# A change to a kernel

A Trainium2 kernel in raw Bass. Each change is traced through the code before it is run; then its result is given, and at the end why.

## The inputs

From the reference program:

~~~python
D_MODEL = 1024
BATCH = 1
SEQ = 256
DEPTH = 1
SSD_D_INNER = 1024
SSD_HEAD_DIM = 64
SSD_HEADS = SSD_D_INNER // SSD_HEAD_DIM
SSD_GROUPS = 2
SSD_STATE = 128
SSD_CONV = 4
SSD_CHUNK = 128
SSD_CONV_DIM = SSD_D_INNER + 2 * SSD_GROUPS * SSD_STATE
ATTN_HEAD_DIM = 128
ATTN_HEADS_PER_GROUP = 4
DILATED_GROUPS = ((128, 1), (512, 4), (2048, 16))
ATTN_HEADS = ATTN_HEADS_PER_GROUP * len(DILATED_GROUPS)
ATTN_WIDTH = ATTN_HEADS * ATTN_HEAD_DIM
ATTN_OUT_WIDTH = ATTN_HEADS_PER_GROUP * ATTN_HEAD_DIM
POOL_WINDOWS = (2, 4, 8, 16)
POOL_WIDTH = 1024
POOL_GROUP_WIDTH = POOL_WIDTH // len(POOL_WINDOWS)
N_BRANCHES = 3
D_FF = 4 * D_MODEL
EPS = 1e-6
IN_SIZES = (SSD_D_INNER, SSD_CONV_DIM, SSD_HEADS, ATTN_WIDTH, ATTN_WIDTH, ATTN_WIDTH, POOL_WIDTH, N_BRANCHES * D_MODEL)
IN_WIDTH = SSD_D_INNER + SSD_CONV_DIM + SSD_HEADS + 3 * ATTN_WIDTH + POOL_WIDTH + N_BRANCHES * D_MODEL
DEPTH_2 = 2
HEAD_DIM = 64
A_Q_HEADS = 8
A_KV_HEADS = 2
WINDOW = 128
N_BUCKETS = 32
def setup_inputs(seed=0):
    out = dict(first_inputs(seed))
    for name, value in second_inputs(seed + 1).items():
        if name != "x":
            out[name + "_2"] = value
    return out
def setup_inputs(seed=0):
    import zlib
    import numpy as np
    out = dict(_drawn_inputs(seed))
    spreads = {}
    factors = {'conv_b': 8.0,
     'd_skip': 6.009,
     'ssd_norm_w': 3.493,
     'q_norm_w': 7.292,
     'k_norm_w': 6.938,
     'pool_scale': 3.257,
     'rel_bias_2': 3.86,
     'norm_mix_w_2': 5.2,
     'norm_ffn_w_2': 6.277,
     'final_norm_w_2': 25.036,
     'attn_sinks_2': 48.611,
     'dn_norm_w_2': 8.0,
     'lru_conv_b_2': 39.894,
     'lru_gate_a_b_2': 200.0,
     'lru_gate_x_b_2': 64.0,
     'moe_router_b_2': 28.536}
    for name, (base, spread) in spreads.items():
        noise = np.random.default_rng([zlib.crc32(name.encode()), seed]).standard_normal(out[name].shape)
        drawn = base * np.exp(spread * noise) if base else spread * noise
        out[name] = jnp.asarray(drawn.astype(out[name].dtype))
    for name, factor in factors.items():
        out[name] = (out[name] * factor).astype(out[name].dtype)
    return out
~~~

## The kernel

This version passes the check below. Parts that the changes do not touch are left out, as marked.

~~~python
import math
from contextlib import ExitStack
import numpy as np
import concourse.bass as bass
from concourse import mybir
P = 128
F32 = mybir.dt.float32
F32R = mybir.dt.float32r
ACT = mybir.ActivationFunctionType
ALU = mybir.AluOpType
AX = mybir.AxisListType
D = 1024
S = 256
KT = D // P
TT = S // P
# ... lines 16 to 22 left out
F_EXPERT = 3584
EXPERTS = 8
ROUNDS = TT * EXPERTS
# ... lines 26 to 114 left out
        self.steps = 0
# ... lines 116 to 119 left out
        for pieces, kt, n, steps in chunks:
# ... lines 121 to 134 left out
def make_plan(w):
    plan = Plan()
# ... lines 137 to 142 left out
    def down(name, a, rows, steps=1):
# ... lines 144 to 176 left out
    gate, up = w["ffn_w_gate_2"][0], w["ffn_w_up_2"][0]
# ... lines 178 to 199 left out
class Lane:
    def __init__(self, eng, step):
        self.eng, self.step, self.count, self.last = eng, step, {}, None
    def __call__(self, ins, sem=None):
        sem = sem or self.step
        ins.then_inc(sem, 1)
        self.count[sem.name] = self.count.get(sem.name, 0) + 1
        self.last = (sem, self.count[sem.name])
    def settle(self):
        self.eng.wait_ge(*self.last)
# ... lines 210 to 212 left out
AS_, AP_, APT, AOT = 13312, 14848, 16384, 17920
PU, PP, PM = 4096, 6144, 8192
# ... lines 215 to 221 stand in the diff
DVB, DKBG, DKDEC = WRAW, WRAW + 1024, WRAW + 2048
DLQ, DDEC, DEGB = 10240, T5_OFF, WQ
# ... lines 224 to 230 left out
LH = LOUT
# ... lines 232 to 237 left out
OT_LOW, PM_LOW, YT_LOW, MIXT = (1152, 1408, 1664, 18944), 11776, SZ, SXX
# ... lines 239 to 243 left out
SLAB_PART = SLAB // 2
SUMS_AT = {2: 5, 4: 1}
def build(nc, w, consts_dram, const_at, out, scratch):
    with ExitStack() as ctx:
        def sb(name, *shape):
            return ctx.enter_context(nc.sbuf_tensor(name, [P, *shape], F32))
        sems = {}
        def sem(name):
            if name not in sems:
                sems[name] = ctx.enter_context(nc.semaphore(name))
            return sems[name]
# ... lines 255 to 258 left out
        gain = sb("gain", D)
# ... lines 260 to 264 left out
        small = sb("small", 640)
        rounds = ctx.enter_context(nc.sbuf_tensor("rounds", [P, 3 + 2 * TT], mybir.dt.int32))
        slot_of = sb("slot_of", TT, ROUNDS + 1)
        h_low = ctx.enter_context(nc.sbuf_tensor("h_low", [P, KT, S], F32R))
        with ExitStack() as early:
            part_high = early.enter_context(nc.sbuf_tensor("part_high", [P, HIGHS, PART], F32R))
            slab, ada, arena_t, ring, hT = (
                early.enter_context(nc.sbuf_tensor(name, [P, *shape], F32))
# ... lines 273 to 275 left out
        with ExitStack() as rounded:
            _, arena_split, ring_low, h_high = (
                rounded.enter_context(nc.sbuf_tensor(name, [P, *shape], F32R))
# ... lines 279 to 283 left out
        AR = alloc_views(arena_split)
        def split_sb(name, *shape):
            return ctx.enter_context(nc.sbuf_tensor(name, [P, *shape], F32R))
# ... lines 287 to 289 left out
        hidden_hl = split_sb("hidden_hl", 2, F_EXPERT // P, P)
        h_split = h_high, h_low
        assert 5 * HALF + 2 * (KT + F_EXPERT // P) * P <= HIGHS * PART + 2 * SLAB + XN
        ps = ctx.enter_context(nc.psum_tensor("ps", [P, 8, 512], F32))
        A = alloc_views(arena_t)
        slab_a = A(SLAB_AT, 3, 2 * D)
        slab_b = slab[:].rearrange("p a n -> p (a n)").rearrange("p (a n) -> p a n", n=D)
        TABLES = {"pool": ("pool_first0", "dist00", POOL_AT), "dist": ("dist00", "bucket_line", DIST_AT)}
        def con(name):
            o, n = const_at[name]
            return consts[:, o:o + n]
        def table(name):
            first, _, at = TABLES[name[:4]]
            o, n = const_at[name]
            return arena_t[:, at + o - const_at[first][0]:at + o - const_at[first][0] + n]
        def split_views(q):
            chunk, k0, k1 = plan.parts[q]
# ... lines 307 to 316 left out
        plan = make_plan(w)
# ... lines 318 to 323 left out
        ssd_ident16, ssd_causal16 = (arena_t[:, SMASK + 64 * i:SMASK + 64 * i + 64].bitcast(mybir.dt.bfloat16)
                                     for i in range(2))
        ident16, causal16 = (arena_t[:, DMASK + 64 * i:DMASK + 64 * i + 64].bitcast(mybir.dt.bfloat16) for i in range(2))
        OPERAND_READY = {name: i + 1 for i, name in enumerate((
            "line_lhs", "dtA", "xs_taken", "ssd_inputs", "yoff_out", "y_normed0", "y_normed1", "mix_done0", "mix_done1",
            "dn_g", "beta_decay", "kb"))}
        PRODUCT_DONE = {name: i + 1 for i, name in enumerate((
            "acum_mm", "xs_turned", "cb_mm", "state_mm", "yoff_mm", "y_turned0", "y_turned1",
            "mix_turned0", "mix_turned1", "dn_gc", "dn_beta", "dn_gcb", *(f"lru_{x_}{g}" for x_ in "ax" for g in range(4))))}
        def cd_tiles(x_, k0, k1):
            off = ((LR if k0 < KT else LOUT) + k0 * S) if x_ == 0 else (LX + k0 * S if k0 < KT else LOW_SC + (k0 - KT) * S)
            return AR(off, (k1 - k0) * S)
        def cd_tile(x_, k):
            return cd_tiles(x_, k, k + 1)
# ... lines 338 to 343 left out
        lin_done = sem("lin_done")
# ... lines 345 to 348 left out
        out_written = sem("out_written")
# ... lines 350 to 352 left out
        GU = F_EXPERT // 512
        E_CHUNKS = 3 * GU
        E_STEPS = 2 * E_CHUNKS
        def half_of(m):
            return landing(m), w_high[:, m % 3, :], w_low[:, m % 2, :]
# ... lines 358 to 360 left out
        def landing(m):
            p = half_at(m)
            if p == 2 * RING:
                return hT[:].rearrange("p k s -> p (k s)")
# ... lines 365 to 371 stand in the diff
        def _(sp):
            for t in range(TT):
                sp.dma_start(x[:, t, :], w["x"][0, t * P:(t + 1) * P, :]).then_inc(x_in, 16)
            sp.dma_start(consts[:, 0:n_early], consts_dram[:, 0:n_early]).then_inc(sem("consts_in"), 16)
            o, n = const_at["bucket_line"]
            sp.dma_start(A(BUCKET_AT, n)[0:33, :], consts_dram[0:33, o:o + n]).then_inc(sem("bias_in"), 16)
            sp.dma_start(A(REL_AT, 8)[0:32, :], w["rel_bias_2"]).then_inc(sem("bias_in"), 16)
# ... lines 379 to 385 left out
            for i, (pieces, kt, n, _) in enumerate(plan.chunks):
# ... lines 387 to 390 left out
                if i == 2 * RING + 1:
                    sp.dma_start(consts[:, n_early:n_const], consts_dram[:, n_early:n_const]).then_inc(rows_in, 16)
                    for name in SPREAD:
                        sp.dma_start(spr(name), w[name].broadcast_to([P, SPREAD[name][1]])).then_inc(rows_in, 16)
                    sp.dma_start(router[:], w["moe_router_w_2"][0].rearrange("(k p) e -> p k e", p=P)
                                 ).then_inc(rows_in, 16)
                if i == plan.stage["ffn"][0] + RING:
                    for at, name in ((LRU_A, "lru_gate_a_w_2"), (LRU_X, "lru_gate_x_w_2")):
                        sp.dma_start(A(at, KT, P), w[name][0].rearrange("n i j -> i n j")).then_inc(sem("tables_in"), 16)
                for name, stage in (("dist", "v"), ("pool", "pool_mix")):
                    if i == plan.stage[stage][0]:
                        first, end, at = TABLES[name]
                        a, b = const_at[first][0], const_at[end][0]
# ... lines 404 to 410 stand in the diff
                    sp.wait_ge(lin_done, lin0("ff2") + 8)
                    sp.dma_start(A(T5_OFF, 8, 256), skew).then_inc(sem("bias_in"), 16)
                for off, src in pieces:
                    m = src.shape[1] * src.shape[2]
                    dst = ring[:, i % RING, off:off + m].rearrange("p (k n) -> p k n", n=src.shape[2])
                    sp.dma_start(dst, src).then_inc(w_landed[i % RING], 16)
            down_rows = moe_down.rearrange("e f d -> (e f) d")
            def expert_half(e, m):
                if m < 4 * GU:
# ... lines 420 to 428 left out
                    sp.wait_ge(sem("low_ready"), e * E_STEPS + (before * E_STEPS + m - HALVES + 1))
# ... lines 430 to 434 left out
            sp.wait_ge(sem("routed"), 1)
            expert_half(0, 2 * RING)
            expert_weights(0, 0, HALVES)
            with sp.Fori(1, EXPERTS) as e:
                expert_weights(0, e)
            sp.wait_ge(sem("vector2"), 6)
            more = sp.value_load(rounds[0:1, 1:2], min_val=0, max_val=EXPERTS)
            with sp.If(more > 0):
                with sp.Fori(0, EXPERTS) as e:
# ... lines 444 to 452 stand in the diff
            uses[i % RING] += len(pieces)
# ... lines 454 to 459 left out
        def _(pool):
            first = ada_w[0].rearrange("(p k) n -> p k n", p=P)
# ... lines 462 to 497 left out
                    pool.wait_ge(sem("operand_ready"), OPERAND_READY["beta_decay"])
# ... lines 499 to 508 left out
            four = slice(0, 4)
            pool.wait_ge(sem("gathered_ready"), 1)
            nc.gpsimd.tensor_copy(tokens_hl[:, 0, four], A(EG, KT, P)[:, four]).then_inc(sem("tokens_high"), 1)
            pool.wait_ge(sem("tokens_high"), 1)
            nc.gpsimd.tensor_tensor(tokens_hl[:, 1, four], A(EG, KT, P)[:, four], tokens_hl[:, 0, four].bitcast(F32),
                                    ALU.subtract).then_inc(sem("tokens_low"), 1)
# ... lines 515 to 531 stand in the diff
                i = plan.stage[name][0] + c
                pieces, kt, n, _ = plan.chunks[i]
# ... lines 534 to 549 left out
            def parts_of(name, c):
                i = plan.stage[name][0] + c
                n = plan.chunks[i][2]
                for q in plan.parts_of[i]:
                    _, k0, k1 = plan.parts[q]
                    _, high, low = split_views(q)
# ... lines 556 to 581 left out
            def token_part(name, c, i, outs, terms=TERMS):
                chunk = plan.stage[name][0] + c
                q = plan.parts_of[chunk][i]
                _, k0, k1 = plan.parts[q]
# ... lines 586 to 715 left out
            pe.wait_ge(sem("operand_ready"), OPERAND_READY["line_lhs"])
# ... lines 717 to 857 left out
            pe.wait_ge(sem("operand_ready"), OPERAND_READY["dtA"])
            pe.matmul(ps[:, 5, 0:32], con("until"), small[:, 32:64], start=True, stop=True)
            pe.matmul(ps[:, 5, 32:48], con("after"), dtA[:, 0, :], start=True, stop=True).then_inc(sem("product_done"), 1)
# ... lines 861 to 885 left out
                pe.wait_ge(sem("operand_ready"), OPERAND_READY[f"y_normed{t}"])
# ... lines 887 to 889 left out
                mm.then_inc(sem("product_done"), 1)
# ... lines 891 to 899 left out
            mm.then_inc(sem("product_done"), 1)
# ... lines 901 to 908 left out
            mm.then_inc(sem("product_done"), 1)
            token_part("z", 0, 3, z0)
            pe.wait_ge(sem("operand_ready"), OPERAND_READY["xs_taken"])
            token_part("z", 1, 0, z1)
            pe.wait_ge(sem("operand_ready"), OPERAND_READY["ssd_inputs"])
# ... lines 914 to 917 left out
            mm.then_inc(sem("product_done"), 1)
# ... lines 919 to 925 left out
            mm.then_inc(sem("product_done"), 1)
# ... lines 927 to 936 left out
                        pe.wait_ge(sem("operand_ready"), OPERAND_READY["yoff_out"])
# ... lines 938 to 949 left out
                pe.wait_ge(sem("operand_ready"), OPERAND_READY[f"mix_done{t}"])
# ... lines 951 to 953 left out
                mm.then_inc(sem("product_done"), 1)
# ... lines 955 to 1057 left out
            pe.wait_ge(sem("operand_ready"), OPERAND_READY["dn_g"])
# ... lines 1059 to 1081 left out
                mm.then_inc(sem("product_done"), 1)
# ... lines 1083 to 1116 left out
            pe.wait_ge(sem("act_params"), 4)
# ... lines 1118 to 1122 left out
            pe.wait_ge(sem("operand_ready"), OPERAND_READY["kb"])
# ... lines 1124 to 1273 left out
                        pe.wait_ge(sem("vector2"), 1 + g // 2)
# ... lines 1275 to 1278 left out
                    mm.then_inc(sem("product_done"), 1)
            for c in range(7):
# ... lines 1281 to 1288 left out
                name, first = (("cd_xy", 0), ("cd_y", 3), ("cd_sc", 4))[(c >= 3) + (c >= 4)]
# ... lines 1290 to 1305 left out
            pe.wait_ge(sem("vector2"), 4)
# ... lines 1307 to 1336 left out
            gather(sem("gathered"))
            pe.wait_ge(sem("vector2"), 6)
# ... lines 1339 to 1344 stand in the diff
                    for h, bank in enumerate(banks):
                        for k in range(k_tiles):
                            for x_ in range(2):
                                pe.matmul(ps[:, bank, :], acts[:, x_, k0 + k, :], high[:, k, h * 512:(h + 1) * 512],
                                          start=(start and k + x_ == 0), stop=False)
                    pe.wait_ge(sem("low_ready"), i * E_STEPS + (m + 1))
                    for h, bank in enumerate(banks):
                        for k in range(k_tiles):
                            mm = pe.matmul(ps[:, bank, :], acts[:, 0, k0 + k, :], low[:, k, h * 512:(h + 1) * 512],
                                           start=False, stop=(stop and k == k_tiles - 1))
                    return mm
                for f in range(GU):
                    if f == 2:
                        pe.wait_ge(sem("expert_out"), i * 2 + 2)
                        pe.wait_ge(sem("selected"), i + 2)
                        number_tokens()
                    for kind in range(2):
                        if f >= 2:
                            pe.wait_ge(sem("moe_hidden") if kind else sem("moe_silu"), i * GU + (f - 1))
                        for half in range(2):
                            m = 4 * f + 2 * kind + half
                            if f + kind == 0:
                                pe.wait_ge(sem("tokens_low"), i * 2 + (half + 1))
                            split_product(m, 512, (2 * kind + f % 2,), tokens_hl, 4 * half, 4,
                                          half == 0, half == 1).then_inc(lin_done, 1)
                    if f:
                        turn_hidden(i, f - 1)
                pe.wait_ge(sem("slot_tokens"), i + 1)
# ... lines 1373 to 1385 stand in the diff
            eps = con("eps")
            def f(o, i, fn, s=None, **kw):
                L(nc.scalar.activation(o, i, fn, **kw), s)
            def copy(o, i, s=None):
                L(nc.scalar.copy(o, i), s)
            def rstd(dst, src, scale, s=None):
                f(dst, src, ACT.Ln, bias=eps, scale=scale)
# ... lines 1393 to 1396 left out
            def root_table():
                f(small[:, 630:631], eps, ACT.Sqrt)
            def half_squares(u, t, h):
                sl = slice(h * 512, (h + 1) * 512)
                ss, root = small[:, 626 + t:627 + t], small[:, 632 + t:633 + t]
# ... lines 1402 to 1406 left out
                    f(root, ss, ACT.Sqrt, sem("norm_root"), bias=root, scale=1.0 / D)
                L.settle()
            def turned_odd(u, t, tiles=range(1, KT, 2)):
                dst = A(H_OF[u], KT, S) if u in H_OF else hT
                act.wait_ge(sem("h_turned"), TT * u + t + 1)
                for k in tiles:
                    f(dst[:, k, t * P:(t + 1) * P], ps[:, 4 * t + k % 2, (k // 2) * P:(k // 2 + 1) * P], ACT.Identity,
                      sem("h_odd"), scale=shift[:, u % 2, k:k + 1],
                      bias=shift[:, u % 2, KT + k:KT + k + 1])
            def h_high(u, r):
                two = slice(2 * r, 2 * r + 2)
# ... lines 1418 to 1455 left out
            f(small[:, 608:624], spread[:, 96:112], ACT.Silu, sem("act_params"))
# ... lines 1457 to 1605 left out
            act.wait_ge(sem("product_done"), PRODUCT_DONE["acum_mm"])
# ... lines 1607 to 1630 left out
            act.wait_ge(sem("product_done"), PRODUCT_DONE["cb_mm"])
# ... lines 1632 to 1637 left out
            act.wait_ge(sem("product_done"), PRODUCT_DONE["state_mm"])
# ... lines 1639 to 1687 left out
                act.wait_ge(sem("product_done"), PRODUCT_DONE[f"y_turned{t}"])
# ... lines 1689 to 1700 left out
                act.wait_ge(sem("product_done"), PRODUCT_DONE[f"mix_turned{t}"])
# ... lines 1702 to 1807 left out
            act.wait_ge(sem("product_done"), PRODUCT_DONE["dn_gc"])
# ... lines 1809 to 1833 left out
            act.wait_ge(sem("product_done"), PRODUCT_DONE["dn_gcb"])
# ... lines 1835 to 1857 left out
            root_table()
            for ci in range(4):
# ... lines 1860 to 1862 left out
                    copy(o_[pb:pb + 64, t, :].rearrange("p (a b e) -> p a b e", b=2, e=64)[:, :, par, :],
                         ps[pb:pb + 64, par, 256:512].rearrange("p (a e) -> p a e", e=64), sem("dn_oc") if par else None)
                if ci % 2:
                    L.settle()
                    f(A(DSQ + 512 * t, 512), o_[:, t, :], ACT.Square, sem("dn_osq"))
                    act.wait_ge(sem("dn_oss"), t + 1)
                    f(small[:, 448 + 8 * t:456 + 8 * t], small[:, 432 + 8 * t:440 + 8 * t], ACT.Sqrt, sem("dn_oroot"),
                      bias=eps, scale=1.0 / 64)
            feed(ffn)
            norm_stage(3)
            def sw_high(c):
                for g in range(2 * c, min(2 * c + 2, 11)):
# ... lines 1875 to 1901 left out
            def lru_sigmoid(name, ns):
                for n in ns:
                    act.wait_ge(sem("product_done"), PRODUCT_DONE[f"{name}{n // 2}"])
                    f(A(LR if name == "lru_a" else LI, KT, S)[:, n, :],
                      ps[:, 4 + n // 2, (n % 2) * S:(n % 2 + 1) * S], ACT.Sigmoid, sem("lru_gate"),
                      bias=col("lru_gate_a_b_2" if name == "lru_a" else "lru_gate_x_b_2", n))
# ... lines 1908 to 1910 left out
            for c in range(7):
# ... lines 1912 to 1914 left out
                if c == 4:
                    L.settle()
                    for n in range(KT):
                        f(A(LA, KT, S)[:, n, :], A(LR, KT, S)[:, n, :], ACT.Exp, sem("scalar2") if n == KT - 1 else None,
                          scale=small[:, 408 + n:409 + n])
# ... lines 1920 to 1929 left out
                    act.wait_ge(sem("vector2"), 3)
# ... lines 1931 to 1938 left out
                for j in range(2):
# ... lines 1940 to 1942 left out
                    if g < 4:
# ... lines 1944 to 1947 left out
                        for n in (2 * g, 2 * g + 1):
                            f(A(LX, KT, S)[:, n, :], raw[:, n, 0:S], ACT.Identity, sem("cd_out1") if n % 2 else None,
                              scale=col("lru_conv_w_2", n), bias=col("lru_conv_b_2", n))
# ... lines 1951 to 1965 left out
            act.dma_start(token_rows.rearrange("(t p) n -> p t n", p=P), A(XN, TT, D)).then_inc(sem("rows_moved"), 16)
            act.wait_ge(sem("vector2"), 5)
# ... lines 1968 to 1972 left out
            def modulated(n, k):
                act.wait_ge(sem("gathered"), n)
                nc.scalar.activation(A(EG, KT, P)[:, k, :], ps[:, 0, k * P:(k + 1) * P], ACT.Identity,
                                     scale=shift[:, 1, k:k + 1], bias=shift[:, 1, KT + k:KT + k + 1])
            def store_output(block, copied):
                act.wait_ge(sem("expert_out"), copied)
                act.dma_start(expert_rows[bass.ds(block * P, P), :], A(EY, D)).then_inc(sem("rows_moved"), 16)
            act.wait_ge(sem("vector2"), 6)
            n_rounds = act.value_load(rounds[0:1, 0:1], min_val=EXPERTS, max_val=ROUNDS)
            act.wait_ge(sem("rows_moved"), 32)
            act.dma_start(A(FROW, D), w["final_norm_w_2"].rearrange("(a n) -> a n", a=1).broadcast_to([P, D])
                          ).then_inc(sem("rows_moved"), 16)
            with act.Fori(0, n_rounds) as i:
                for m in range(E_STEPS):
                    whole, high, _ = half_of(m)
# ... lines 1988 to 1991 left out
                    nc.scalar.copy(high, whole).then_inc(sem("high_ready"), 1)
                    if m == 3:
                        store_output(i, i * 2 + 2)
                    if m >= 4 and m % 4 == 0 and m <= 4 * GU:
                        c = m // 4 - 1
                        if c >= 2:
                            act.wait_ge(sem("moe_hidden"), i * GU + (c - 1))
                        nc.scalar.activation(A(ES, 2, 512)[:, c % 2, :], ps[:, c % 2, :], ACT.Silu
                                             ).then_inc(sem("moe_silu"), 1)
                    if m >= 10 and m % 4 == 2 and m < 10 + 4 * GU:
                        c = (m - 10) // 4
                        act.wait_ge(sem("hidden_turned"), i * GU + (c + 1))
                        nc.scalar.copy(hidden_hl[:, 0, 4 * c:4 * c + 4, :].rearrange("p a b -> p (a b)"), ps[:, 6 + c % 2, :]
                                       ).then_inc(sem("hidden_copied"), 1)
                    if 33 <= m < 37:
                        modulated(i + 3, m - 33)
# ... lines 2008 to 2021 stand in the diff
            V = nc.vector
            def tt(o, a, b, op, s=None):
                L(V.tensor_tensor(o, a, b, op), s)
            def ts(o, a, c1, op, c2=None, op2=None, s=None):
                if op2 is None:
                    L(V.tensor_scalar(o, a, c1, None, op), s)
                else:
                    L(V.tensor_scalar(o, a, c1, c2, op, op2), s)
            def stt(o, a, c, b, op, op2, s=None):
                L(V.scalar_tensor_tensor(out=o, in0=a, scalar=c, in1=b, op0=op, op1=op2), s)
            def copy(o, i, s=None):
                L(V.tensor_copy(o, i), s)
# ... lines 2034 to 2041 left out
            def first_add(g):
                h = g // 4
                dve.wait_ge(sem(f"slab_in{g % 3}"), 32 * (g // 3 + 1))
                half = ada[:, 0:2 * D].rearrange("p (a n) -> p a n", n=D)[:, :, h * 512:(h + 1) * 512]
# ... lines 2046 to 2070 left out
                dve.wait_ge(sem("act_params"), 1)
# ... lines 2072 to 2076 left out
                   A(REL_AT, 8)[0:33, :].unsqueeze(2).broadcast_to([33, 8, P]), ALU.mult, sem("operand_ready"))
# ... lines 2078 to 2129 left out
                dve.wait_ge(sem("norm_root"), TT * u + t + 1)
# ... lines 2131 to 2206 left out
                        tt(mix[:, t, :], mix[:, t, :], tmp[:, t, :], ALU.add, sem("operand_ready") if i == 2 else None)
# ... lines 2208 to 2281 left out
            dve.wait_ge(sem("act_params"), 3)
# ... lines 2283 to 2353 left out
               small[:, 0:16].unsqueeze(1).broadcast_to([P, 2, 16]), ALU.mult, sem("operand_ready"))
# ... lines 2355 to 2387 left out
            dve.wait_ge(sem("product_done"), PRODUCT_DONE["xs_turned"])
# ... lines 2389 to 2396 left out
            L(V.memset(small[:, 638:639], 0.0), sem("operand_ready"))
# ... lines 2398 to 2401 left out
            L(V.memset(small[:, 638:639], 0.0), sem("operand_ready"))
# ... lines 2403 to 2424 left out
            dve.wait_ge(sem("product_done"), PRODUCT_DONE["yoff_mm"])
            for g in range(2):
                tt(heads(A(SXD, D)[:, g * 512:(g + 1) * 512], 8), heads(ps[:, g, :], 8),
                   per_head(small[:, 272 + 8 * g:280 + 8 * g], 8), ALU.mult, sem("operand_ready") if g else None)
# ... lines 2429 to 2455 left out
                       s=sem("operand_ready") if g else None)
# ... lines 2457 to 2532 left out
               small[:, 16:24].unsqueeze(1).broadcast_to([P, 2, 8]), ALU.mult, sem("operand_ready"))
# ... lines 2534 to 2612 left out
            tt(small[:, SBG:SBG + 16], beta, eg, ALU.mult, sem("operand_ready"))
            dve.wait_ge(sem("product_done"), PRODUCT_DONE["dn_beta"])
            dve.wait_ge(sem("l2_normed"), 2)
            tt(A(DKB, 1024), A(DQKV + 1024, 1024), ps[:, 4:6, :].rearrange("p a b -> p (a b)"), ALU.mult,
               sem("operand_ready"))
# ... lines 2618 to 2662 left out
            o_ = A(DO, TT, 512)
            by_head = lambda a: a.rearrange("p (h e) -> p h e", e=64)
            def gate_out(t):
                dve.wait_ge(sem("dn_osq"), t + 1)
                L(V.tensor_reduce(small[:, 432 + 8 * t:440 + 8 * t], by_head(A(DSQ + 512 * t, 512)), AX.X, ALU.add),
                  sem("dn_oss"))
                dve.wait_ge(sem("dn_oroot"), t + 1)
                r = small[:, 448 + 8 * t:456 + 8 * t]
                L(V.reciprocal(r, r))
                L.settle()
                tt(by_head(o_[:, t, :]), by_head(o_[:, t, :]), r.unsqueeze(2).broadcast_to([P, 8, 64]), ALU.mult)
                L.settle()
# ... lines 2675 to 2763 left out
                    ts(Rf, Rf, -1.0, ALU.mult, 0.0, ALU.max, s=sem("vector2"))
# ... lines 2765 to 2792 left out
                        L(V.memset(small[:, 638:639], 0.0), sem("vector2"))
# ... lines 2794 to 2823 left out
            top, best = [small[:, 568 + 2 * i:570 + 2 * i] for i in range(2)], small[:, 572:574]
# ... lines 2825 to 2841 left out
            tt(mask, pick[0], pick[1], ALU.add, sem("vector2"))
            tt(small[:, 502:504], top[1], top[0], ALU.subtract, sem("vector2"))
# ... lines 2844 to 2871 left out
            stt(over, rank, -1.0 * P, over, ALU.mult, ALU.add)
            L.settle()
            for j in range(2):
                tt(pick[j], pick[j], over, ALU.mult)
                L.settle()
# ... lines 2877 to 2884 stand in the diff
            def modulate(n, tiles):
                dve.wait_ge(sem("gathered"), n)
# ... lines 2887 to 2890 left out
            def gathered_low(n, four):
# ... lines 2892 to 2906 stand in the diff
            dve.wait_ge(sem("tokens_high"), 2)
            V.tensor_tensor(tokens_hl[:, 1, 4:8], gathered[:, 4:8], tokens_hl[:, 0, 4:8].bitcast(F32), ALU.subtract
                            ).then_inc(sem("tokens_low"), 1)
            with dve.Fori(0, n_rounds) as i:
                def hidden_product(f):
                    dve.wait_ge(sem("moe_silu"), i * GU + (f + 1))
                    dve.wait_ge(lin_done, i * E_STEPS + (plan.steps + 4 * f + 4))
                    if f >= 2:
                        dve.wait_ge(sem("hidden_turned"), i * GU + (f - 1))
                    V.tensor_tensor(A(EH, 2, 512)[:, f % 2, :], A(ES, 2, 512)[:, f % 2, :], ps[:, 2 + f % 2, :],
                                    ALU.mult).then_inc(sem("moe_hidden"), 1)
                for m in range(E_STEPS):
                    whole, high, low = half_of(m)
                    if m == 2 + 4 * GU:
                        hidden_product(GU - 1)
                    dve.wait_ge(sem("high_ready"), i * E_STEPS + (m + 1))
# ... lines 2923 to 2929 stand in the diff
                        dve.wait_ge(sem("routed"), i + 4)
                        V.tensor_copy(rounds[:, 2 + 2 * TT:3 + 2 * TT], ps[:, 4, 0:1]).then_inc(sem("slot_tokens"), 1)
                    if m >= 6 and m % 4 == 2 and m < 2 + 4 * GU:
                        hidden_product((m - 6) // 4)
                    if m >= 10 and m % 4 == 2 and m < 10 + 4 * GU:
                        f = (m - 10) // 4
                        dve.wait_ge(sem("hidden_copied"), i * GU + (f + 1))
                        high, low = (hidden_hl[:, j, 4 * f:4 * f + 4, :].rearrange("p a b -> p (a b)") for j in range(2))
                        V.tensor_tensor(low, ps[:, 6 + f % 2, :], high.bitcast(F32), ALU.subtract)
                    if 33 <= m < 37:
                        ins = modulate(i + 3, (m - 29,))
                        if m == 36:
# ... lines 2942 to 2968 stand in the diff
    "w_out", "w_ff1", "w_ff2", "c_2", "rel_bias_2", "ada_w_2", "ada_b_2", "norm_mix_w_2", "norm_ffn_w_2",
# ... lines 2970 to 2974 left out
def program(nc, shapes):
    w = {n: nc.dram_tensor(f"in_{n}", shapes[n], F32, kind="ExternalInput").ap() for n in _INS}
# ... lines 2977 to 2990 left out
~~~

## The check

Each version is built for the chip and then run in the instruction-level simulator with its race detector on. The run must end, and the outputs must be finite and agree with the reference within bounds. A version can fail by a data race, a semaphore race, a deadlock, NaN or inf, wrong values, a read of memory that it has not written, or a refusal by the build. The simulator fills memory that was never written with NaN and refuses most reads of bytes that still belong to an earlier tile. The race detector takes semaphore waits and drains, with what follows from them, as order. Queue order serves between TensorE's matmuls and transposes, except in the row-tile case below; on another engine it does not order a compute instruction's write after an earlier compute instruction's read, whatever the distance. It also counts as data races, when nothing orders them, two engines on one PSUM bank and 32-partition quadrant, reads included; two matmuls from different row tiles of one tiling mode into one bank and quadrant; and two Pool instructions in which different Q7 cores both read or both write the same 16 partitions, the cores being counted from each operand's start partition. A wait on an engine's compute instruction covers its earlier compute instructions. Most reads of SBUF or PSUM bytes last written under another tensor's name are refused, padding included.

## Change 1, to the kernel above

~~~diff
--- before.py
+++ after.py
@@ -215,7 +215,9 @@
 SRAW, SX, SZ, SXC, SXX, SXD, SB, SST, SCB = 4096, 7296, 10368, 12416, 14464, 16512, 17536, 17792, 18816
 SE, SMASK = 6144, 19416
 FH, FT, FP = 2048, 13312, 15360
-XN, EG, EH, ES, ESEL, EY, MO, FROW, ECHOICE = 10240, 12288, 13312, 14336, 15360, 16128, 17152, 18176, 10240
+XN, EG, EH, ES, ESEL, ELAST, EROW, EY, MO, FROW = 10240, 12288, 13312, 14336, 15360, 15616, 15872, 16128, 17152, 18176
+EROWS = (9216, 11264)
+GATE1, GATE2, GATE_LAST, LAST_AT, LAST_TMP = 400, 402, 404, 406, 408
 DOUT, DQKV, DKB, DGS, WRAW = 0, 2048, 5120, 6144, 7168
 WS, WPT, T5_OFF, WQ, WK, WV = 10276, 12324, 14372, 16420, 17444, 17956
 WRS = WS
@@ -365,7 +367,8 @@
             return ring[:, p // 2, (p % 2) * HALF:(p % 2 + 1) * HALF]
         assert E_STEPS % HALVES == 0 and HALF == KT * S
         ROUND_USES = E_STEPS // HALVES
-        expert_rows = nc.dram_tensor("expert_rows", ((ROUNDS + 1) * P, D), F32, kind="Internal").ap()
+        expert_rows = nc.dram_tensor("expert_rows", (ROUNDS * P, D), F32, kind="Internal").ap()
+        last_slots = nc.dram_tensor("last_slots", (TT * P,), F32, kind="Internal").ap()
         token_rows = nc.dram_tensor("token_rows", (TT * P, D), F32, kind="Internal").ap()
         moe_gate, moe_up, moe_down = w["moe_w_gate_2"][0], w["moe_w_up_2"][0], w["moe_w_down_2"][0]
         @block.sync
@@ -404,7 +407,7 @@
                         sp.wait_ge(sem("line_out"), 16)
                         sp.dma_start(A(at, b - a), consts_dram[:, a:b]).then_inc(sem("tables_in"), 16)
                 if i == plan.stage["gate_b"][0]:
-                    sp.dma_start(expert_rows[(EXPERTS + 1) * P:, :], moe_down[0, 0:EXPERTS * P, :]
+                    sp.dma_start(expert_rows[EXPERTS * P:, :], moe_down[0, 0:EXPERTS * P, :]
                                  ).then_inc(sem("rows_moved"), 16)
                 if i == plan.stage["qkv_b"][0]:
                     skew = bass.AP(tensor=scratch.tensor, offset=127, ap=[[8 * 384 - 1, P], [384, 8], [1, 256]])
@@ -444,9 +447,11 @@
                     expert_weights(EXPERTS, e)
             sp.end_ifs()
             for t in range(TT):
-                sp.wait_ge(sem("x_final"), TT + t + 1)
-                sp.dma_start(out[0, t * P:(t + 1) * P, :], A(ECHOICE + 2 * t * D, D)).then_inc(out_written, 16)
-            sp.wait_ge(out_written, 16 * TT)
+                for h in range(2):
+                    sl = slice(h * 512, (h + 1) * 512)
+                    sp.wait_ge(sem("x_final"), 2 * TT + 2 * t + h + 1)
+                    sp.dma_start(out[0, t * P:(t + 1) * P, sl], A(EROWS[t], D)[:, sl]).then_inc(out_written, 16)
+            sp.wait_ge(out_written, 16 * 2 * TT)
         landed_at = []
         uses = [0] * RING
         for i, (pieces, *_) in enumerate(plan.chunks):
@@ -515,17 +520,62 @@
             pool.wait_ge(sem("vector2"), 6)
             n_rounds = pool.value_load(rounds[0:1, 0:1], min_val=EXPERTS, max_val=ROUNDS)
             slot_token = rounds[:, 2 + 2 * TT:3 + 2 * TT].bitcast(mybir.dt.uint32)
-            pool.wait_ge(sem("slot_tokens"), 1)
+            L = Lane(pool, sem("pool_step"))
+            G = nc.gpsimd
+            def two(c):
+                return small[:, c:c + 2]
+            top = two(568), two(570)
+            gate = two(GATE1), two(GATE2)
+            limit, back, in_last = small[:, LAST_TMP:LAST_TMP + 1], (two(LAST_TMP + 2), two(LAST_TMP + 4)), \
+                (two(LAST_TMP + 6), two(LAST_TMP + 8))
+            L(G.tensor_scalar(limit, small[:, 572:573], 1.0 * P, -1.0, ALU.mult, ALU.add))
+            L.settle()
+            for j in range(2):
+                L(G.tensor_scalar(back[j], top[j], limit, None, ALU.subtract))
+                L(G.tensor_scalar(top[j], top[j], limit, None, ALU.min))
+            L.settle()
+            for j in range(2):
+                L(G.tensor_copy(rounds[:, 2 + TT * j:2 + TT * j + TT], top[j]))
+                L(G.tensor_scalar(in_last[j], back[j], 0.5, None, ALU.is_ge))
+            L.settle()
+            for j in range(2):
+                L(G.tensor_tensor(back[j], back[j], in_last[j], ALU.mult))
+            L.settle()
+            L(G.tensor_tensor(two(LAST_AT), back[0], back[1], ALU.add))
+            L.settle()
+            L(G.tensor_scalar(two(LAST_AT), two(LAST_AT), -1.0, None, ALU.add))
+            L.settle()
+            pool.dma_start(last_slots.rearrange("(p t) -> p t", t=TT), two(LAST_AT)).then_inc(sem("last_slots"), 16)
+            pool.wait_ge(sem("gates"), 1)
+            for j in range(2):
+                L(G.tensor_tensor(in_last[j], in_last[j], gate[j], ALU.mult))
+            L.settle()
+            for j in range(2):
+                L(G.tensor_tensor(gate[j], gate[j], in_last[j], ALU.subtract))
+            L(G.tensor_tensor(two(GATE_LAST), in_last[0], in_last[1], ALU.add))
+            pool.wait_ge(sem("last_slots"), 16)
+            pool.dma_start(A(EROW, TT * P), last_slots.rearrange("(a n) -> a n", a=1).broadcast_to([P, TT * P])
+                           ).then_inc(sem("last_slots"), 16)
+            pool.wait_ge(sem("last_slots"), 32)
+            by_tile = A(EROW, P, TT).rearrange("p n t -> p t n")
+            L(G.tensor_scalar(A(ELAST, TT, P), by_tile, con("token_number")[:, 0:1], None, ALU.is_equal),
+              sem("last_ready"))
+            L.settle()
             with pool.Fori(0, n_rounds) as i:
+                pool.wait_ge(sem("slot_tokens"), i + 1)
                 pool.indirect_dma_start(A(XN, D), None, token_rows, bass.IndirectOffsetOnAxis(ap=slot_token, axis=0)
                                         ).then_inc(sem("tokens_fetched"), 16)
-                pool.wait_ge(sem("slot_tokens"), i + 2)
-            pool.wait_ge(sem("scalar2"), 6)
-            for t in range(TT):
-                for j in range(2):
+            pool.wait_ge(sem("rows_moved"), n_rounds * 16 + 48)
+            for j in range(2):
+                for t in range(TT):
                     row = rounds[:, 2 + TT * j + t:3 + TT * j + t].bitcast(mybir.dt.uint32)
-                    pool.indirect_dma_start(A(ECHOICE + (2 * t + j) * D, D), None, expert_rows,
-                                            bass.IndirectOffsetOnAxis(ap=row, axis=0)).then_inc(sem(f"chosen{t}"), 16)
+                    pool.indirect_dma_start(A(EROWS[t], D), None, expert_rows, bass.IndirectOffsetOnAxis(ap=row, axis=0)
+                                            ).then_inc(sem(f"chosen{t}"), 16)
+                for t in range(TT):
+                    pool.wait_ge(sem(f"chosen{t}"), 16 * (j + 1))
+                    L(G.scalar_tensor_tensor(out=x[:, t, :], in0=A(EROWS[t], D), scalar=gate[j][:, t:t + 1], in1=x[:, t, :],
+                                             op0=ALU.mult, op1=ALU.add), sem("x_gathered"))
+                L.settle()
         @block.tensor
         def _(pe):
             def weights(name, c):
@@ -1339,6 +1389,19 @@
             pe.wait_ge(sem("gain_out"), 5)
             n_rounds = pe.value_load(rounds[0:1, 0:1], min_val=EXPERTS, max_val=ROUNDS)
             with pe.Fori(0, n_rounds) as i:
+                def last_product(m, acts, k0):
+                    high, low = (a.rearrange("p (k n) -> p k n", n=D) for a in half_of(m)[1:])
+                    pe.wait_ge(sem("high_ready"), i * E_STEPS + (m + 1))
+                    for h in range(2):
+                        sl = slice(h * 512, (h + 1) * 512)
+                        for k in range(2):
+                            for x_ in range(2):
+                                pe.matmul(ps[:, 4 + h, :], acts[:, x_, k0 + k, :], high[:, k, sl], start=False, stop=False)
+                        if h == 0:
+                            pe.wait_ge(sem("low_ready"), i * E_STEPS + (m + 1))
+                        for k in range(2):
+                            mm = pe.matmul(ps[:, 4 + h, :], acts[:, 0, k0 + k, :], low[:, k, sl], start=False, stop=(k == 1))
+                        mm.then_inc(sem("half_summed") if h == 0 else lin_done, 1)
                 def split_product(m, n, banks, acts, k0, k_tiles, start, stop):
                     high, low = (a.rearrange("p (k n) -> p k n", n=n) for a in half_of(m)[1:])
                     pe.wait_ge(sem("high_ready"), i * E_STEPS + (m + 1))
@@ -1373,13 +1436,23 @@
                 for f in range(GU):
                     for half in range(2):
                         m = 4 * GU + 2 * f + half
-                        split_product(m, D, (4, 5), hidden_hl, 4 * f + 2 * half, 2,
-                                      f + half == 0, f == GU - 1 and half == 1).then_inc(lin_done, 1)
+                        if m == E_STEPS - 1:
+                            last_product(m, hidden_hl, 4 * f + 2 * half)
+                        else:
+                            split_product(m, D, (4, 5), hidden_hl, 4 * f + 2 * half, 2, f + half == 0, False
+                                          ).then_inc(lin_done, 1)
                     if f == 0:
                         turn_hidden(i, GU - 1)
                     if f == 1:
                         pe.wait_ge(sem("tokens_fetched"), i * 16 + 16)
                         turn_fetched()
+            pe.wait_ge(sem("last_ready"), 1)
+            pe.wait_ge(sem("tokens_low"), n_rounds * 2 + 2)
+            for t in range(TT):
+                for h in range(2):
+                    pe.wait_ge(sem("expert_out"), n_rounds * 2 + (h + 1))
+                    pe.matmul(ps[:, 2 * t + h, :], A(ELAST, TT, P)[:, t, :], A(EY, D)[:, h * 512:(h + 1) * 512],
+                              start=True, stop=True).then_inc(sem("last_rows"), 1)
         @block.scalar
         def _(act):
             L = Lane(act, sem("act_step"))
@@ -2008,14 +2081,18 @@
                     if m == 37:
                         act.wait_ge(sem("high_ready"), i * E_STEPS + (m + 1))
                         gathered_high(i + 3)
-            store_output(n_rounds, n_rounds * 2 + 2)
-            act.wait_ge(sem("rows_moved"), n_rounds * 16 + 64)
-            f(small[:, 630:631], eps, ACT.Sqrt, sem("scalar2"))
+            root_table()
             for t in range(TT):
-                act.wait_ge(sem("x_final"), t + 1)
-                f(A(FROW - D, D), x[:, t, :], ACT.Square, accum_out=small[:, 626 + t:627 + t])
-                L.settle()
-                f(small[:, 632 + t:633 + t], small[:, 626 + t:627 + t], ACT.Sqrt, sem("norm_root"), bias=eps, scale=1.0 / D)
+                for h in range(2):
+                    act.wait_ge(sem("x_final"), 2 * t + h + 1)
+                    ss, root = small[:, 626 + t:627 + t], small[:, 632 + t:633 + t]
+                    f(A(FROW - D + 512 * h, 512), x[:, t, h * 512:(h + 1) * 512], ACT.Square, accum_out=ss)
+                    L.settle()
+                    if h == 0:
+                        f(root, ss, ACT.Identity, bias=eps, scale=1.0 / D)
+                    else:
+                        f(root, ss, ACT.Sqrt, sem("norm_root"), bias=root, scale=1.0 / D)
+                    L.settle()
         @block.vector
         def _(dve):
             L = Lane(dve, sem("dve_step"))
@@ -2877,8 +2954,6 @@
                 L(V.tensor_reduce(top[j], pick[j], AX.X, ALU.add))
                 L.settle()
                 ts(top[j], top[j], (EXPERTS + 1.0) * P - 1.0, ALU.add)
-                L.settle()
-                copy(rounds[:, 2 + TT * j:2 + TT * j + TT], top[j])
             L.settle()
             L(V.memset(small[:, 638:639], 0.0), sem("vector2"))
             gathered = A(EG, KT, P)
@@ -2892,15 +2967,20 @@
                 dve.wait_ge(sem("tokens_high"), n)
                 V.tensor_tensor(tokens_hl[:, 1, four], A(EG, KT, P)[:, four], tokens_hl[:, 0, four].bitcast(F32),
                                 ALU.subtract).then_inc(sem("tokens_low"), 1)
-            def copy_output(n_done, moved):
-                dve.wait_ge(lin_done, n_done)
-                dve.wait_ge(sem("rows_moved"), moved)
-                for h in range(2):
-                    sl = slice(h * 512, (h + 1) * 512)
-                    V.tensor_tensor(A(EY, D)[:, sl], ps[:, 4 + h, :], gain[:, sl], ALU.mult).then_inc(sem("expert_out"), 1)
+            def copy_half(h):
+                sl = slice(h * 512, (h + 1) * 512)
+                V.tensor_tensor(A(EY, D)[:, sl], ps[:, 4 + h, :], gain[:, sl], ALU.mult).then_inc(sem("expert_out"), 1)
             n_rounds = dve.value_load(rounds[0:1, 0:1], min_val=EXPERTS, max_val=ROUNDS)
             for h in range(2):
                 modulate(h + 1, range(4 * h, 4 * h + 4)).then_inc(sem("gathered_ready"), 1)
+            first, second = small[:, GATE1:GATE1 + 2], small[:, GATE2:GATE2 + 2]
+            e = small[:, 500:502]
+            dve.wait_ge(sem("scalar2"), 5)
+            ts(first, e, 1.0, ALU.add)
+            L.settle()
+            L(V.reciprocal(first, first))
+            L.settle()
+            tt(second, e, first, ALU.mult, sem("gates"))
             dve.wait_ge(sem("gathered_ready"), 2)
             dve.wait_ge(sem("tokens_low"), 1)
             V.tensor_copy(tokens_hl[:, 0, 4:8], gathered[:, 4:8]).then_inc(sem("tokens_high"), 1)
@@ -2923,7 +3003,10 @@
                     dve.wait_ge(lin_done, i * E_STEPS + (plan.steps + m - 1))
                     V.tensor_tensor(low, whole, high.bitcast(F32), ALU.subtract).then_inc(sem("low_ready"), 1)
                     if m == 2:
-                        copy_output(i * E_STEPS + plan.steps, i * 16 + 48)
+                        dve.wait_ge(lin_done, i * E_STEPS + plan.steps)
+                        dve.wait_ge(sem("rows_moved"), i * 16 + 48)
+                        for h in range(2):
+                            copy_half(h)
                     if m == 3:
                         build_selection(i + 1).then_inc(sem("selected"), 1)
                     if m == 12:
@@ -2942,27 +3025,26 @@
                             ins.then_inc(sem("gathered_ready"), 1)
                     if m in (38, 39):
                         gathered_low(i + 3, slice(4 * (m - 38), 4 * (m - 37)))
-            copy_output(n_rounds * E_STEPS + plan.steps, n_rounds * 16 + 48)
-            first, second = small[:, 574:576], small[:, 500:502]
-            V.memset(small[:, 637:638], 0.0).then_inc(sem("slot_tokens"), 1)
-            ts(first, second, 1.0, ALU.add)
-            L.settle()
-            L(V.reciprocal(first, first))
-            L.settle()
-            tt(second, second, first, ALU.mult)
-            L.settle()
+            dve.wait_ge(sem("rows_moved"), n_rounds * 16 + 48)
+            dve.wait_ge(sem("half_summed"), n_rounds)
+            copy_half(0)
+            dve.wait_ge(lin_done, n_rounds * E_STEPS + plan.steps)
+            copy_half(1)
+            dve.wait_ge(sem("x_gathered"), 2 * TT)
             for t in range(TT):
-                dve.wait_ge(sem(f"chosen{t}"), 32)
-                for j, weight in enumerate((first, second)):
-                    stt(x[:, t, :], A(ECHOICE + (2 * t + j) * D, D), weight[:, t:t + 1], x[:, t, :], ALU.mult, ALU.add,
-                        sem("x_final") if j else None)
-                    L.settle()
+                for h in range(2):
+                    sl = slice(h * 512, (h + 1) * 512)
+                    dve.wait_ge(sem("last_rows"), 2 * t + h + 1)
+                    stt(x[:, t, sl], ps[:, 2 * t + h, :], small[:, GATE_LAST + t:GATE_LAST + t + 1], x[:, t, sl],
+                        ALU.mult, ALU.add, sem("x_final"))
             for t in range(TT):
                 dve.wait_ge(sem("norm_root"), 12 + t + 1)
                 L(V.reciprocal(small[:, 602 + t:603 + t], small[:, 632 + t:633 + t]))
                 L.settle()
-                stt(A(ECHOICE + 2 * t * D, D), x[:, t, :], small[:, 602 + t:603 + t], A(FROW, D), ALU.mult, ALU.mult,
-                    sem("x_final"))
+                for h in range(2):
+                    sl = slice(h * 512, (h + 1) * 512)
+                    stt(A(EROWS[t], D)[:, sl], x[:, t, sl], small[:, 602 + t:603 + t], A(FROW, D)[:, sl],
+                        ALU.mult, ALU.mult, sem("x_final"))
 _INS = [
     "x", "c", "w_ada", "b_ada", "norm1_w", "norm2_w", "w_in", "conv_w", "conv_b", "dt_bias", "a_log", "d_skip",
     "ssd_norm_w", "w_ssd_out", "q_norm_w", "k_norm_w", "w_attn_out", "w_pool_mix", "pool_scale", "w_pool_out",
~~~

### Trace

1. The hunks in order.
- Layout: ELAST 15616, EROW 15872, EROWS 9216 and 11264, and `small` columns 400 to 417. ECHOICE goes.
- DRAM: `expert_rows` loses one block and `last_slots` (256 floats) is new.
- SP: the prefill starts at `EXPERTS * P`. The output goes out in four halves on `x_final` 5 to 8.
- Pool, before the loop: a Lane on `pool_step`, arithmetic on `top`, `back`, `in_last` and the gates, a DRAM round trip, and ELAST.
- Pool, after the loop: two rounds of row gathers and adds into `x`, with `x_gathered`.
- PE: `last_product` with `half_summed`, then four selection matmuls into banks 0 to 3 with `last_rows`.
- ACT: the last store and the `scalar2` 6 increment go. Squares run by halves.
- DVE: the int copy of `top` goes, the gates move before the rounds, the last output is copied by halves, and the tail adds the last block.

2. Row numbering. Round i-1 is stored to block i, and `top` carries an offset of (EXPERTS+1)*P-1, so a last-round row lies in block n.
With n = 8, `limit` = 1023. A token at last-round slot 0 has row 1024, so `back` = 1, `in_last` = 1 and LAST_AT = 0. Tokens outside the last round get -1.
A clamped row is 1023, inside block 7, and its gate becomes 0. With n = 16 the greatest row read is 2047 of 2048. This relies on column 572 holding the round count; its writer is left out.

3. Prefill shape. The tensor has 16 blocks; from block 8 on there are 1024 rows, and the source is `moe_down[0, 0:1024]`. Blocks 0 to 7 are stored by the at least eight rounds. Shape and coverage agree.

4. `rows_moved`. Prefill and token rows make 32, FROW makes 48, and each `store_output(i)` adds 16. After n rounds the total is n*16+48, which the Pool gathers and the DVE tail both await. Dropping the extra store matches dropping the old +64.

5. Pool's first block, instruction by instruction. `pool.wait_ge(sem("vector2"), 6)` covers the DVE writes of `top` if 6 is the final memset. The printed increments (mask, difference, memset) and the waits 4, 5, 6 fit that.
`limit` is written and `L.settle()` follows, so its readers are ordered. Then comes, for j = 0:
`L(G.tensor_scalar(back[j], top[j], limit, None, ALU.subtract))`
`L(G.tensor_scalar(top[j], top[j], limit, None, ALU.min))`
The first reads `small[:, 568:570]`. The second writes those same eight bytes per partition.

6. Does anything order that write after that read? `Lane.__call__` only attaches `then_inc`; only `settle` waits. The loop has no `L.settle()` between the two instructions, and the next one stands after both trips.
The subtract's increment to `pool_step` 2 is not awaited before the min is issued. Both instructions are on Pool, and the check's rule is that queue order on an engine other than TensorE does not order a write after an earlier read, at any distance.
For j = 1 the pair on 570:572 repeats this. The later settle covers both instructions but comes after the conflict.

7. Could the hardware's own structure excuse it? The Trainium skill, in "GPSIMD Engine Reference", says that consecutive Pool instructions are not a barrier and that completion gates only what waits on the semaphore. It also says that each core walks its own partitions in turn, so the values would likely come out right on the chip. The detector counts only waits and drains, so the pair remains unordered for it.

8. The rest of Pool's preamble. `rounds` copies and `is_ge` follow a settle. The `back` product is in place within one instruction and settles. LAST_AT is written, settled, decremented in place and settled before its DMA.
The gates are read after `gates` reaches 1, which DVE raises with the write of `second`; the reads of `first` are covered too. `in_last` is updated and settled, then only read. The EROW load follows `last_slots` 16 and its reader waits for 32. No second conflict shows here.

9. Scratch columns. 408 to 415 were the scales of an ACT Exp that carries `scalar2`; that stage precedes `vector2` 6. Other users of 400 to 407 and 416 to 417 are left out, so nothing rests on them.

10. Rounds loop on Pool. Before, it waited for 1 and then for i+2; now it waits for i+1 at the top, giving the same fetch points 1 to n. The dropped memset supplied only the old n+1. No hang.

11. PE last step, m = 41. Bank 4 takes its eight high and two low matmuls, the last raising `half_summed`; bank 5 then raises `lin_done` once, so E_STEPS stays 42 per round.
`low_ready` is awaited inside h = 0 and also covers h = 1. DVE reads bank 4 at `half_summed` n while PE writes bank 5, a different bank.

12. PE tail. Banks 0 to 3 were last read by ACT's modulate (bank 0), DVE's modulate (bank 1) and DVE's hidden products (banks 2 and 3). `tokens_low` 2n+2 follows `tokens_high` and DVE's own earlier work, so it covers them. `expert_out` reaches 2n, then 2n+1 and 2n+2 for the two EY halves, as waited. ELAST is covered by `last_ready`.

13. Tail of the output. Pool's adds settle before the second gather reuses EROWS, and DVE waits for `x_gathered` 4. DVE's first four `x_final` gate ACT's squares and the next four gate SP. ACT's h = 0 root is ss/D+eps, and h = 1 adds its own ss/D before the square root. A settle follows each stage, so `ss` is free when it is rewritten.

14. Weighing. Counts, shapes and row arithmetic agree wherever lines are printed. The subtract and min pair on `top[j]` is straight-line code run once on every schedule, before the final products, with no wait between read and write. The forecast is a data race report on `small` columns 568 to 569. The remaining doubt is whether the detector treats this Pool pair as strictly as its rule reads.

Verdict before the run: it fails with a data race (chance of passing: 14 in 100).

### Result

The version was refused by the build.

~~~text
ValueError: I-1297: Engine Pool is invalid for TensorScalarPtr instruction. Must be DVE. A scalar_tensor_tensor runs only on the Vector engine (DVE), and the compiler refuses the program. Use nc.vector.scalar_tensor_tensor
  line 3070, in kernel: arrays["in_consts"] = program(nc, {n: inputs[n].shape for n in _INS})
  line 3063, in program: build(nc, w, consts_dram, at, out, scratch)
  line 464, in build: @block.gpsimd
  line 576, in _: L(G.scalar_tensor_tensor(out=x[:, t, :], in0=A(EROWS[t], D), scalar=gate[j][:, t:t + 1], in1=x[:, t, :],
~~~

## Trying a fix

The message's line 576 is the Pool block's `L(G.scalar_tensor_tensor(out=x[:, t, :], ...`; it becomes a `TensorScalarPtr`, valid only on DVE. Change 1 moved this gated add from DVE's `stt` to Pool. Product and sum must be two Pool instructions with a settle between; this keeps the adds out of DVE's tail. Two more points stand beside it. Steps 5 and 6 name the `subtract` and `min` pair on `top[j]`, which here gets a settle. The change also adds seven semaphores, `pool_step`, `last_slots`, `gates`, `last_ready`, `x_gathered`, `half_summed` and `last_rows`, and the build runs out of them at `dn_osq`. Their signals can continue the counts of `operand_ready` (12), `product_done` (20), `vector2` (6), `lin_done` and the two `chosen` semaphores, after those counts' earlier increments.

~~~diff
--- before.py
+++ after.py
@@ -521,5 +521,6 @@
             n_rounds = pool.value_load(rounds[0:1, 0:1], min_val=EXPERTS, max_val=ROUNDS)
             slot_token = rounds[:, 2 + 2 * TT:3 + 2 * TT].bitcast(mybir.dt.uint32)
-            L = Lane(pool, sem("pool_step"))
+            L = Lane(pool, sem("operand_ready"))
+            L.count[L.step.name] = len(OPERAND_READY)
             G = nc.gpsimd
             def two(c):
@@ -533,4 +534,6 @@
             for j in range(2):
                 L(G.tensor_scalar(back[j], top[j], limit, None, ALU.subtract))
+            L.settle()
+            for j in range(2):
                 L(G.tensor_scalar(top[j], top[j], limit, None, ALU.min))
             L.settle()
@@ -546,6 +549,6 @@
             L(G.tensor_scalar(two(LAST_AT), two(LAST_AT), -1.0, None, ALU.add))
             L.settle()
-            pool.dma_start(last_slots.rearrange("(p t) -> p t", t=TT), two(LAST_AT)).then_inc(sem("last_slots"), 16)
-            pool.wait_ge(sem("gates"), 1)
+            pool.dma_start(last_slots.rearrange("(p t) -> p t", t=TT), two(LAST_AT)).then_inc(sem("chosen0"), 16)
+            pool.wait_ge(sem("vector2"), 7)
             for j in range(2):
                 L(G.tensor_tensor(in_last[j], in_last[j], gate[j], ALU.mult))
@@ -554,11 +557,10 @@
                 L(G.tensor_tensor(gate[j], gate[j], in_last[j], ALU.subtract))
             L(G.tensor_tensor(two(GATE_LAST), in_last[0], in_last[1], ALU.add))
-            pool.wait_ge(sem("last_slots"), 16)
+            pool.wait_ge(sem("chosen0"), 16)
             pool.dma_start(A(EROW, TT * P), last_slots.rearrange("(a n) -> a n", a=1).broadcast_to([P, TT * P])
-                           ).then_inc(sem("last_slots"), 16)
-            pool.wait_ge(sem("last_slots"), 32)
+                           ).then_inc(sem("chosen1"), 16)
+            pool.wait_ge(sem("chosen1"), 16)
             by_tile = A(EROW, P, TT).rearrange("p n t -> p t n")
-            L(G.tensor_scalar(A(ELAST, TT, P), by_tile, con("token_number")[:, 0:1], None, ALU.is_equal),
-              sem("last_ready"))
+            L(G.tensor_scalar(A(ELAST, TT, P), by_tile, con("token_number")[:, 0:1], None, ALU.is_equal))
             L.settle()
             with pool.Fori(0, n_rounds) as i:
@@ -573,7 +575,8 @@
                                             ).then_inc(sem(f"chosen{t}"), 16)
                 for t in range(TT):
-                    pool.wait_ge(sem(f"chosen{t}"), 16 * (j + 1))
-                    L(G.scalar_tensor_tensor(out=x[:, t, :], in0=A(EROWS[t], D), scalar=gate[j][:, t:t + 1], in1=x[:, t, :],
-                                             op0=ALU.mult, op1=ALU.add), sem("x_gathered"))
+                    pool.wait_ge(sem(f"chosen{t}"), 16 * (j + 2))
+                    L(G.tensor_scalar(A(EROWS[t], D), A(EROWS[t], D), gate[j][:, t:t + 1], None, ALU.mult))
+                    L.settle()
+                    L(G.tensor_tensor(x[:, t, :], x[:, t, :], A(EROWS[t], D), ALU.add))
                 L.settle()
         @block.tensor
@@ -1402,5 +1405,5 @@
                         for k in range(2):
                             mm = pe.matmul(ps[:, 4 + h, :], acts[:, 0, k0 + k, :], low[:, k, sl], start=False, stop=(k == 1))
-                        mm.then_inc(sem("half_summed") if h == 0 else lin_done, 1)
+                        mm.then_inc(sem("product_done") if h == 0 else lin_done, 1)
                 def split_product(m, n, banks, acts, k0, k_tiles, start, stop):
                     high, low = (a.rearrange("p (k n) -> p k n", n=n) for a in half_of(m)[1:])
@@ -1447,5 +1450,5 @@
                         pe.wait_ge(sem("tokens_fetched"), i * 16 + 16)
                         turn_fetched()
-            pe.wait_ge(sem("last_ready"), 1)
+            pe.wait_ge(sem("operand_ready"), len(OPERAND_READY) + 19)
             pe.wait_ge(sem("tokens_low"), n_rounds * 2 + 2)
             for t in range(TT):
@@ -1453,5 +1456,5 @@
                     pe.wait_ge(sem("expert_out"), n_rounds * 2 + (h + 1))
                     pe.matmul(ps[:, 2 * t + h, :], A(ELAST, TT, P)[:, t, :], A(EY, D)[:, h * 512:(h + 1) * 512],
-                              start=True, stop=True).then_inc(sem("last_rows"), 1)
+                              start=True, stop=True).then_inc(lin_done, 1)
         @block.scalar
         def _(act):
@@ -2981,5 +2984,5 @@
             L(V.reciprocal(first, first))
             L.settle()
-            tt(second, e, first, ALU.mult, sem("gates"))
+            tt(second, e, first, ALU.mult, sem("vector2"))
             dve.wait_ge(sem("gathered_ready"), 2)
             dve.wait_ge(sem("tokens_low"), 1)
@@ -3027,13 +3030,13 @@
                         gathered_low(i + 3, slice(4 * (m - 38), 4 * (m - 37)))
             dve.wait_ge(sem("rows_moved"), n_rounds * 16 + 48)
-            dve.wait_ge(sem("half_summed"), n_rounds)
+            dve.wait_ge(sem("product_done"), n_rounds + len(PRODUCT_DONE))
             copy_half(0)
             dve.wait_ge(lin_done, n_rounds * E_STEPS + plan.steps)
             copy_half(1)
-            dve.wait_ge(sem("x_gathered"), 2 * TT)
+            dve.wait_ge(sem("operand_ready"), len(OPERAND_READY) + 27)
             for t in range(TT):
                 for h in range(2):
                     sl = slice(h * 512, (h + 1) * 512)
-                    dve.wait_ge(sem("last_rows"), 2 * t + h + 1)
+                    dve.wait_ge(lin_done, n_rounds * E_STEPS + (plan.steps + 2 * t + h + 1))
                     stt(x[:, t, sl], ps[:, 2 * t + h, :], small[:, GATE_LAST + t:GATE_LAST + t + 1], x[:, t, sl],
                         ALU.mult, ALU.add, sem("x_final"))
~~~

The two Pool forms already build, and the new settles order both pairs. Pool's lane counts 19 steps through ELAST and 27 through the sums, on top of 12; PE and DVE wait for exactly those. All seven added semaphores go, so the total returns to that of the passing version. The risks are a miscounted shared semaphore, a waiter in a left-out line, and whether 9216 to 10239 and `small` columns 400 to 417 are free. Passing is somewhat more likely than not. Chance of passing: 60 in 100.

The patched version passed the check.

The run confirms that the build accepts the split product and sum and that the patched version passes; it was not run on a chip. The patch cures the fault, at the price of a settle inside each tile. "must be two Pool instructions" holds only if the adds stay on Pool. `chosen0` and `chosen1` had no earlier increments: the `last_slots` copies come first. No printed message shows the shortage at `dn_osq`, and the totals 12, 20 and 6 rest partly on left-out lines. The settle before `min` was not tested alone.

## Why change 1 failed

The rule that decides comes from the message: the fused scalar and tensor operation is legal on the Vector engine alone, and the build checks this as each instruction is made. Before the change the vector block's `stt` helper protected these lines, since it calls `V.scalar_tensor_tensor`. The refusal precedes any race check. Product and sum as separate Pool operations, with a wait between, compute the same update up to rounding.

On a chip. The build refuses this version, so no program exists and nothing reaches a chip.

The trace in hindsight. Step 13 passed the failing line with "Pool's adds settle before the second gather reuses EROWS". It checked only the waits and assumed that a call legal in the vector block stays legal under `G`. The diff shows the move in print: `stt(...)` leaves the vector block and `G.scalar_tensor_tensor` enters Pool. The engine rule itself comes from the message.

Steps 5, 6 and 14 rested the verdict on the subtract and min pair on `top[j]`. The build stopped before any race check, so that run neither confirms nor refutes the forecast. The patched version puts a settle between the two, so its pass does not settle it either. By the check's rule as printed, nothing in the failing version orders the pair. Step 7 infers fairly from the skill that one core finishes its share before it starts the next instruction.

No step counts the semaphore names. The change brings in seven: `pool_step`, `last_slots`, `gates`, `last_ready`, `x_gathered`, `half_summed` and `last_rows`. The Trainium skill, in its quick reference, gives a NeuronCore 256 hardware semaphores, and some of those are reserved, so a change that adds names needs that count as well.

Step 11 miscounts: `last_product` gives bank 4 four high and two low matmuls, not eight and two.

To carry over. When a change moves arithmetic from the Vector engine to Pool, check each operation's legality on Pool before its ordering: `scalar_tensor_tensor` is refused there, while here a `tensor_scalar` with mult followed by a `tensor_tensor` with add is accepted, with a wait between the two.
